# A change to a kernel

A Trainium2 kernel in raw Bass. Each change is traced through the code before it is run; then its result is given, and at the end why.

## The inputs

From the reference program:

~~~python
D_MODEL = 1024
BATCH = 1
SEQ = 1024
DEPTH = 1
N_MIXERS = 2
N_A_LAYERS = (DEPTH + N_MIXERS - 1) // N_MIXERS
N_B_LAYERS = DEPTH // N_MIXERS
A_HEADS = D_MODEL // 128
A_HEAD_DIM = 128
A_V_DIM = 128
Q_RANK = 256
KV_RANK = 256
IDX_HEADS = 8
IDX_DIM = 64
TOPK_MAX = 256
Q_BLOCK = 128
A_IN = Q_RANK + KV_RANK + IDX_DIM + IDX_HEADS
NUM_BUCKETS = 32
MAX_DISTANCE = 128
G_HEADS = 4
G_KD = D_MODEL // 2
G_VD = D_MODEL
G_DK = G_KD // G_HEADS
G_DV = G_VD // G_HEADS
G_RANK = 16
GATE_TAU = 16.0
CHUNK = 64
B_IN = 2 * G_KD + 2 * G_VD + G_RANK
D_FF = 2816
CONV_WIDTH = 3
EPS = 1e-6
N_META = 16
HEAD_DIM = 64
ATTN_HEADS = (D_MODEL // 2) // HEAD_DIM
KV_HEADS = 2
GQA_GROUP = ATTN_HEADS // KV_HEADS
ATTN_WIDTH = ATTN_HEADS * HEAD_DIM
KV_WIDTH = KV_HEADS * HEAD_DIM
LRU_WIDTH = D_MODEL // 2
LRU_BLOCKS = 8
LRU_BLOCK = LRU_WIDTH // LRU_BLOCKS
LRU_C = 8.0
CONV_WIDTH_2 = 4
WINDOW = 128
BLOCK = 128
PAD = BLOCK - N_META
MIX_WIDTH = ATTN_WIDTH + LRU_WIDTH
NEG = -1e30
def setup_inputs(seed=0):
    out = dict(first_inputs(seed))
    for name, value in second_inputs(seed + 1).items():
        if name != "x":
            out[name + "_2"] = value
    return out
def setup_inputs(seed=0):
    import zlib
    import numpy as np
    out = dict(_drawn_inputs(seed))
    spreads = {}
    factors = {'rel_bias': 3.861,
     'a_g_cq': 3.954,
     'g_mix': 2.908,
     'f_conv_b': 4.479,
     'b_a_2': 45.091,
     'b_x_2': 22.216,
     'attn_sinks_2': 8.0}
    for name, (base, spread) in spreads.items():
        noise = np.random.default_rng([zlib.crc32(name.encode()), seed]).standard_normal(out[name].shape)
        drawn = base * np.exp(spread * noise) if base else spread * noise
        out[name] = __import__('jax').numpy.asarray(drawn.astype(out[name].dtype))
    for name, factor in factors.items():
        out[name] = (out[name] * factor).astype(out[name].dtype)
    return out
~~~

## The kernel

This version passes the check below. Parts that the changes do not touch are left out, as marked.

~~~python
from contextlib import ExitStack
from math import ceil, log
import numpy as np
import concourse.bass as bass
from concourse import mybir
P = 128
F32 = mybir.dt.float32
F32R = mybir.dt.float32r
I32 = mybir.dt.int32
ALU = mybir.AluOpType
ACT = mybir.ActivationFunctionType
AX = mybir.AxisListType
D, T = 1024, 1024
KT = D // P
# ... lines 15 to 116 left out
def select_keys(c, d, score, mask, heads, latent):
# ... lines 118 to 132 left out
    with ExitStack() as st:
# ... lines 134 to 136 left out
        names = ("count", "goal", "took", "step", "step_up", "pos", "neg", "sgn", "up", "down", "final", "above", "keep",
# ... lines 138 to 149 left out
        with nc.Block() as block:
# ... lines 151 to 273 left out
            def _(pool):
# ... lines 275 to 279 left out
                def factor(name, mask, high, low):
                    then(nc.gpsimd.tensor_scalar(s[name][:, :], s[mask][:, :], high - low, low, ALU.mult, ALU.add))
                def next_pair(i):
                    then(nc.gpsimd.tensor_tensor(raised[i % 2][:, :], cand[i % 2][:, :], s["up"][:, :], ALU.mult))
# ... lines 284 to 294 left out
                for qt in range(FIRST_SCORED):
                    then(nc.gpsimd.memset(at(mask, qt), 0.0))
                    part = mask[:, mask_at(qt) + qt * P:mask_at(qt + 1)]
                    then(nc.gpsimd.affine_select(out=part, in_=part, compare_op=ALU.is_ge, fill=FAR, base=0,
# ... lines 299 to 304 left out
                factor("step_up", "pos", 0.25, -0.125)
                factor("step", "pos", 0.125, -0.25)
                for i, e in enumerate(EXPS + [None], 1):
                    high, low = (1.5, 0.75) if e is None else (2.0 ** e, 2.0 ** -e)
                    factor("up", "pos", high, low)
                    factor("down", "neg", high, low)
# ... lines 311 to 348 left out
    def product(self, nc, n, x_hi, x_lo, bank=None):
# ... lines 350 to 385 left out
def front(c, d, work, first, idx):
# ... lines 387 to 431 left out
    A, B, C, S = pair
    flat = lambda t: t[:, :, :].rearrange("p a b -> p (a b)")
    both = lambda ap: ap.rearrange("p (a b) -> p a b", a=2)
    cols = lambda j: slice(j * P, (j + 1) * P)
# ... lines 436 to 462 left out
    with st, nc.Block() as block:
# ... lines 464 to 529 left out
        def _(pe):
            def total(of, src, to, need, count):
                pe.wait_ge(need, count)
                for j in range(QT):
                    mm = nc.tensor.matmul(to[:, j:j + 1], src[:, cols(j)], c.ones[:, 0:1], start=True, stop=True)
                mm.then_inc(totals, 1)
            def spread(i, to):
                pe.wait_ge(inverted, i + 1)
                for j in range(QT):
                    mm = nc.tensor.matmul(flat(to)[:, cols(j)], rstd[:, 8 * i + j:8 * i + j + 1].to_broadcast([P, P]),
                                          c.ident[:, :], start=True, stop=True)
                mm.then_inc(spread_s, 1)
            def first_products(k, f):
                for ch in range(2):
                    s = slice(ch * 512, ch * 512 + 512)
                    mm = three_products(nc, pair[f][:, ch, :], w1_hi[:, k, cols(f)], w1_lo[:, k, cols(f)],
                                        x_hi[:, k, s], x_lo[:, k, s], k == 0, k == KT - 1)
                return mm
            def bias_products(fs, of, to):
                for i, f in enumerate(fs):
                    mm = nc.tensor.matmul(to[:, i:i + 1], of[:, cols(i)], c.ones[:, 0:1], start=True, stop=True)
                mm.then_inc(biased, 1)
            def kv_products(f, to, chs, k0=0, k1=KT):
                for k in range(k0, k1):
                    if f == 0 and k % (KT // 2) == 0:
                        pe.wait_ge(w2_lo_s, k // (KT // 2) + 1)
                    for ch in chs:
                        s = slice(ch * 512, ch * 512 + 512)
                        mm = three_products(nc, to[:, ch, :], w2_hi[:, k, cols(f)], w2_lo[:, k, cols(f)],
# ... lines 559 to 561 left out
            def query(h):
# ... lines 563 to 568 left out
                for k in range(2):
                    if h == 0:
                        pe.wait_ge(cq_lo_s, k + 1)
                    for ch in range(2):
                        s = slice(ch * 512, ch * 512 + 512)
                        at = cols(2 * h + k)
# ... lines 575 to 577 left out
            def dot(n):
# ... lines 579 to 592 left out
                head = q[:, h, cols(qt)]
# ... lines 594 to 621 left out
            for qt in range(QT):
                mm = nc.tensor.transpose(B[:, 1, 8 * qt:8 * qt + 8], key[64:72, cols(qt)], c.ident[64:72, 64:72])
# ... lines 624 to 1164 left out
class Units:
    def __init__(self, n_up, sizes, down_order, pool_until):
        self.n_up, self.sizes, self.down_order, self.pool_until = n_up, sizes, down_order, pool_until
        self.up = [(x, i) for x in range(EARLY) for i in (P1, P2)]
        self.up += [(x, i) for x in range(n_up) for i in range(7) if x >= EARLY or i > P2]
        self.first_down = len(self.up)
# ... lines 1171 to 1177 left out
        self.all = self.up + self.down
# ... lines 1179 to 1197 left out
def mixer_out_ffn(c, d, work, xs, first_out):
# ... lines 1199 to 1204 left out
    with ExitStack() as st:
# ... lines 1206 to 1216 left out
        wo23 = [tuple(at(f"wo{n}_{part}", SLOT(0) + 8 * KB * n + 4 * KB * i, [P, KT * P], F32R)
                      for i, part in enumerate(("hi", "lo"))) for n in range(2)]
# ... lines 1219 to 1245 left out
        root, rstd, root_f, scale, scale2, part, last = (c.sb(st, n, [P, KT]) for n in (
            "root", "rstd", "root_f", "scale", "scale2", "scaled_sum", "rstd_out"))
        with ExitStack() as early:
            up = [c.ps(early, f"up{i}", [P, 2, 512]) for i in range(2)]
# ... lines 1250 to 1262 left out
        bank = lambda n: up[n % 4 // 2][:, n % 2, :]
# ... lines 1264 to 1269 left out
        def w_parts(n):
            return (first_hi[n], first_lo[n]) if n < 2 else (w_hi[n % 3], w_lo[n % 3])
        EARLY_AT = ((0, 0), (0, 0), (0, 1), (1, 0), (1, 1), (0, 0), (0, 1), (1, 0))
        def source(n):
            w, i = units.all[n]
            if i in (P1, P2) and w < EARLY:
                buffer, f = EARLY_AT[w]
                whole = raw[buffer][:, f, :] if w else first_raw[:, :]
                return whole[:, 0:512] if i == P1 else whole[:, 512:1024]
            t = raw[w % 2] if w < PAIRS else raws[units.place[w][1]]
            row, lo = {P1: (0, 0), P2: (0, 512), P7: (1, 0), P6: (1, 0), P5: (0, 0), P3: (0, 512), P4: (1, 512)}[i]
            return t[:, row, lo:lo + 512]
        def buffer_of(w):
            return w % 2 if w < PAIRS else units.place[w][1]
        def early_loads(w, f):
            return sum(at == (w % 2, f) for at in EARLY_AT[1:])
        def loads_before(w, f):
            if w < PAIRS:
                return w // 2 + 1 + early_loads(w, f)
            q, j = units.place[w]
            in_down = sum(size > j for size in SIZES_2[:q + 1])
            return in_down + (PAIRS // 2 + early_loads(j, f) if j < 2 else 0)
        def step_of(n):
            w, i = units.all[n]
            return 7 * units.place[w][0] + i
        wo_loaded = [c.sem(f"wo_loaded{i}") for i in range(2)]
        m_hi_s, m_lo_s, wo_hi_s, wo_lo_s, wo_done, wo_free, sq_added = (c.sem(n) for n in (
            "m_hi", "m_lo", "wo_hi", "wo_lo", "wo_done", "wo_free", "square_added"))
        totals, rooted, inverted, spread_s, mixed, h_s, u_hi_s, u_s, h_squared, h_added, h_total = (c.sem(n) for n in (
            "totals", "rooted", "inverted", "spread", "mix_scaled", "h_done", "u_hi", "u_lo", "h_squared", "h_added",
            "h_totals"))
        kept, back = c.sem("x_kept"), c.sem("x_back")
        p2_kept = [c.sem(f"p2_kept{x}") for x in range(EARLY)]
        p2_back = [c.sem(f"p2_back{i}") for i in range(2)]
        first_loaded = c.sem("first_w_loaded")
        raw_s = [[c.sem(f"w{j}_{f}_loaded") for f in range(2)] for j in range(len(raws))]
        w_hi_s, pool_lo, dve_lo, sums = (c.sem(n) for n in ("w_hi", "w_lo_pool", "w_lo_dve", "w_sums"))
        t12_s, full_s, diff_s, t_hi_s, t_lo_s = (c.sem(n) for n in (
            "x12_scaled", "t_full", "x_diff", "t_hi", "t_lo"))
        done, p_s, u2_s, y_s, c11_s, c22_s, c12_s, c21_s, v_s, act_r, act_g, g_s, t_s = (c.sem(n) for n in (
            "unit_done", "p_copied", "u2", "y", "c11", "c22", "c12", "c21", "u2_p7", "relu_act", "gate_act", "gate_dve",
            "gate_sums"))
        spilled = [c.sem(f"spilled{i}") for i in range(2)]
        g_loaded = [c.sem(f"gate_loaded{i}") for i in range(4)]
        gate_hi_s, gate_lo_s, act_sum, dve_sum, joined = (c.sem(n) for n in (
            "gate_hi", "gate_lo", "sum_started", "sum_added", "sums_joined"))
        end_o_loaded, end_o_hi_s, end_o_lo_s, end_g_loaded, end_g_hi_s, end_g_lo_s = (c.sem(n) for n in (
            "end_o_loaded", "end_o_hi", "end_o_lo", "end_g_loaded", "end_g_hi", "end_g_lo"))
        down_s, added = c.sem("down_done"), c.sem("down_added")
        f_rooted, f_scaled, y_squared, y_added, y_total, y_weighed, y_rooted, y_inverted, y_spread, y_scaled = (
            c.sem(n) for n in ("f_rooted", "f_scaled", "y_squared", "y_added", "y_total", "y_weighed", "y_rooted",
                               "y_inverted", "y_spread", "y_scaled"))
        out_pool, out_dve, stored = c.sem("out_pool"), c.sem("out_dve"), c.sem("stored")
        PIECES = (slice(0, 512), slice(512, 768), slice(768, 1024))
        cols = [slice(p.start // P, p.stop // P) for p in PIECES]
        piece_sum = [piece[0][:, 0:512], piece[1][:, 0:256], None]
# ... lines 1326 to 1333 stand in the diff
            return KT + KK_ORDER.index(k) + 1
        def wo_parts(n):
            return wo23[n - 2] if n in (2, 3) else (o_hi[n % 2], o_lo[n % 2])
        def buffer_free(n):
            return n - 3 if n in (4, 5) else n - 1
        def sums_before(n):
            return 7 * (n // KT) + n % KT
        with nc.Block() as block:
            @block.sync
            def _(sp):
                def load_wo(n):
                    if n >= 4:
                        sp.wait_ge(wo_lo_s, n - 3)
                    sp.dma_start(o_raw[n % 2][:, :], d["w_out_2"][n % KT]).then_inc(wo_loaded[n % 2], 16)
                def load_up(x, f):
                    sp.dma_start(raw[x % 2][:, f, :], d["w_ff1"][2 * x + f]).then_inc(raw_s[x % 2][f], 16)
                def load_down(q, j, f):
                    sp.dma_start(raws[j][:, f, :], d["w_ff2"][2 * units.pairs[q][j] + f]).then_inc(raw_s[j][f], 16)
                def load_gate(b):
                    w, i = units.all[UP + b]
                    if b >= 4:
                        sp.wait_ge(gate_lo_s, b - 3)
                    q, j = units.place[w]
                    if i == P1:
                        sp.wait_ge(spilled[(w - PAIRS) % 2], 16 * SPILLS * ((w - PAIRS) // 2 + 1))
                    at_block = BLOCK[i] * 512
                    sp.dma_start(gate_raw[b % 4][:, :], d["gates"][w - PAIRS][:, at_block:at_block + 512])\
                        .then_inc(g_loaded[b % 4], 16)
                for n in range(2, 4):
                    load_wo(n)
                sp.dma_start(first_raw[:, :], d["w_ff1"][0]).then_inc(first_loaded, 16)
                for n in range(4, N):
                    load_wo(n)
                sp.wait_ge(wo_lo_s, N - 2)
                def load_early(x):
                    buffer, f = EARLY_AT[x]
                    sp.dma_start(raw[buffer][:, f, :], d["w_ff1"][2 * x]).then_inc(raw_s[buffer][f], 16)
                def keep_p2(x):
                    sp.wait_ge(p_s, 2 * x + 2)
                    sp.dma_start(d["p2_keep"][x], early_p2[x]).then_inc(p2_kept[x], 16)
                def bring_p2(x):
                    if x >= 2:
                        sp.wait_ge(spilled[x % 2], 16 * SPILLS * (x // 2))
                    sp.dma_start(blk(x, 0), d["p2_keep"][x]).then_inc(p2_back[x % 2], 16)
                load_early(1)
                load_early(2)
                sp.wait_ge(wo_done, N - 1)
                load_early(3)
                sp.wait_ge(wo_done, N)
                load_early(4)
                keep_p2(0)
                sp.wait_ge(pool_lo, units.low[3])
                load_early(5)
                keep_p2(1)
# ... lines 1388 to 1501 left out
            def _(pe):
# ... lines 1503 to 1580 left out
                    hi, lo = w_parts(n)
                    bank_free(x, i)
                    weights_ready(n)
                    for kk in range(HALF):
                        if x == 0:
                            pe.wait_ge(t_lo_s, HALF * (P7, P6, P5, P3, P4).index(i) + kk + 1)
                        mm = three_products(nc, UP_BANK[i], hi[:, col4[kk]], lo[:, col4[kk]], b_hi[i][:, kk, :],
                                            b_lo[i][:, kk, :], kk == 0, kk == HALF - 1)
                    mm.then_inc(done, 1)
                def set_free(s):
                    if s == 0:
                        pe.wait_ge(p_s, EARLY + PAIRS)
                        pe.wait_ge(c11_s, PAIRS)
                        pe.wait_ge(u2_s, PAIRS)
                        pe.wait_ge(y_s, PAIRS)
                    elif s == 1:
                        pe.wait_ge(v_s, PAIRS)
                        pe.wait_ge(c21_s, PAIRS)
                        pe.wait_ge(c12_s, PAIRS)
                        pe.wait_ge(f_rooted, 1)
                    elif s < 9:
                        pe.wait_ge(act_sum, s - 1)
                    else:
                        pe.wait_ge(dve_sum, s - 8)
                def down_unit(n):
                    w, i = units.all[n]
                    b, s = n - UP, step_of(n)
                    (q, j), g = units.place[w], b % 4
                    hi, lo = w_parts(n)
                    if j == 0:
                        set_free(s)
                    weights_ready(n)
                    pe.wait_ge(gate_lo_s, b + 1)
                    for t in range(HALF):
                        mm = three_products(nc, sets[s % 2][:, t, :], hi[:, col4[t]], lo[:, col4[t]], gate_hi[g][:, :],
                                            gate_lo[g][:, :], j == 0, j == SIZES_2[q] - 1)
                    mm.then_inc(done, 1)
                def last_down(q, t):
                    m, h = KT * q + t, t // HALF
                    if m < 4:
                        pe.wait_ge(dve_sum, 7 * ENDS - 1)
                    else:
                        pe.wait_ge(added, m - 3)
                    for j in range(2):
                        w = slice((j * HALF + t % HALF) * P, (j * HALF + t % HALF + 1) * P)
                        mm = three_products(nc, ring(m)[:, 0:wide[q]], end_o_hi[h][:, w], end_o_lo[h][:, w],
                                            g_hi[j][:, PIECES[q]], g_lo[j][:, PIECES[q]], j == 0, j == 1)
                    mm.then_inc(down_s, 1)
                def sum_y(q):
                    pe.wait_ge(y_added, 7 * (q + 1))
                    for j in range(wide[q] // P):
                        mm = nc.tensor.matmul(y_total_at[q][:, j:j + 1], piece_sum[q][:, j * P:(j + 1) * P],
                                              c.ones[:, 0:1], start=True, stop=True)
                    mm.then_inc(y_total, 1)
# ... lines 1635 to 1641 stand in the diff
                    pe.wait_ge(y_inverted, q + 1)
                    if q == 2:
                        pe.wait_ge(added, 2 * KT + 5)
                    for j in range(wide[q] // P):
                        n = cols[q].start + j
                        mm = nc.tensor.matmul(y_spread_at[q][:, j * P:(j + 1) * P],
                                              last[:, n:n + 1].to_broadcast([P, P]), c.ident[:, :], start=True,
                                              stop=True)
                    mm.then_inc(y_spread, 1)
                for k in range(KT):
                    pe.wait_ge(m_lo_s, k + 1)
                    for n in range(2):
                        mm = mixer_step(n, k)
                        if k == KT - 1:
                            mm.then_inc(wo_done, 1)
                for n in range(2, KT):
                    mixer(n)
                pe.wait_ge(m_lo_s, N)
                mixer(KT)
                sum_squares(0)
                mixer(KT + 1)
                spread(0)
                for n in range(KT + 2, N):
                    mixer(n)
                early_product(0, 0, HALF)
                sum_squares(1)
                early_product(1, 0, 2)
                spread(1)
                early_product(1, 2, HALF)
                for n in range(2, 2 * EARLY):
                    early_product(n, 0, HALF)
                    if n == 8:
                        sum_h(0, acc[0])
                for n in range(2 * EARLY, UP):
                    up_unit(n)
                    if n == units.at[(13, P7)]:
                        sum_h(1, work[:, 0, span[1]])
                for n in range(UP, ALL):
                    down_unit(n)
                pe.wait_ge(end_o_lo_s, 2)
                pe.wait_ge(end_g_lo_s, 2)
                for t in range(KT):
                    last_down(0, t)
                for q in (1, 2):
                    for t in range(KT):
                        if q == 2 and t == 4:
                            spread_y(0)
# ... lines 1689 to 1699 stand in the diff
                def split(a, k):
                    nc.scalar.copy(x_hi[a][:, k, :], work[:, k, META + 512 * a:META + 512 * (a + 1)])\
                        .then_inc(m_hi_s, 1)
                def weights_wo(n):
                    act.wait_ge(wo_loaded[n % 2], 16 * (n // 2))
                    if n >= 4:
                        act.wait_ge(wo_done, buffer_free(n))
                    nc.scalar.copy(wo_parts(n)[0][:, :], o_raw[n % 2][:, :]).then_inc(wo_hi_s, 1)
                def mixed_out(n):
                    a, k = n // KT, n % KT
                    act.wait_ge(wo_done, n + 1)
                    if n == 0:
                        act.wait_ge(m_lo_s, N)
                    nc.scalar.copy(work[:, k, span[a]], bank(n))
                    if k and sums_before(n - 2) > 0:
                        act.wait_ge(sq_added, sums_before(n - 2))
                    nc.scalar.activation(sq[n % 2] if k else acc[a][:, :], bank(n), ACT.Square).then_inc(wo_free, 1)
                def take_root(a):
                    act.wait_ge(totals, a + 1)
                    nc.scalar.activation(root[:, 4 * a:4 * a + 4], out[1][:, 1, 4 * a:4 * a + 4], ACT.Sqrt,
                                         bias=c.eps[:, 0:1], scale=1.0 / D).then_inc(rooted, 1)
                def u_high(k):
                    act.wait_ge(h_s, k + 1)
                    if k >= HALF:
                        act.wait_ge(pool_lo, 2)
                    nc.scalar.activation(b_hi[k // HALF][:, k % HALF, :], tok(k, span[0]), ACT.Identity,
                                         scale=c.col("g_pre_ffn", k)).then_inc(u_hi_s, 1)
                    nc.scalar.activation(work[:, k, span[0]], tok(k, span[0]), ACT.Square).then_inc(h_squared, 1)
                def weights_high(n):
                    w, i = units.all[n]
                    if n >= 5:
                        act.wait_ge(done, n - 2)
                    elif n > 2:
                        act.wait_ge(wo_done, N)
                    if i in (P1, P2) and w < EARLY:
                        if w == 0:
                            act.wait_ge(first_loaded, 16)
                        else:
                            buffer, f = EARLY_AT[w]
                            act.wait_ge(raw_s[buffer][f], 16 * EARLY_AT[1:w + 1].count((buffer, f)))
                    elif i == P4:
                        act.wait_ge(raw_s[buffer_of(w)][1], 16 * loads_before(w, 1))
                    elif i in RAW_KIND:
                        act.wait_ge(raw_s[buffer_of(w)][0], 16 * loads_before(w, 0))
                    else:
                        act.wait_ge(sums, units.combined[n])
                    nc.scalar.copy(w_parts(n)[0][:, :], source(n)).then_inc(w_hi_s, 1)
                def early_out(n):
                    x, i = units.all[n]
                    act.wait_ge(done, n + 1)
                    if i == P1:
                        act.wait_ge(h_added, 7)
                        nc.scalar.copy(early_p1[x], bank(n)).then_inc(p_s, 1)
                    else:
# ... lines 1754 to 1927 left out
                def y_square(q, t):
                    m = KT * q + t
                    act.wait_ge(added, m + 1)
                    if q == 2:
                        to = end_square[t]
# ... lines 1933 to 1940 left out
                def y_root(q):
                    act.wait_ge(y_weighed, q + 1)
                    nc.scalar.activation(root[:, cols[q]], part[:, cols[q]], ACT.Sqrt, bias=c.eps[:, 0:1],
# ... lines 1944 to 1953 left out
            def _(dve):
# ... lines 1955 to 2234 left out
                weights_low(18)
                weights_sum(19)
                for n in range(17, ALL):
                    if n - 1 < UP:
                        unit_out(*units.all[n - 1])
                    w, i = units.all[n]
                    if n + 2 < UP:
                        if not units.on_pool(n + 2):
                            weights_low(n + 2)
                        if n + 3 in units.combined:
                            weights_sum(n + 3)
                        if n + 3 == UP:
                            gate_low(0)
                    else:
                        if n + 3 in units.combined:
                            weights_sum(n + 3)
                        if n + 3 < ALL:
                            gate_low(n + 3 - UP)
                        if n + 2 < ALL:
                            weights_low(n + 2)
                    if n >= UP:
                        q, j = units.place[w]
                        if j == 0 and 7 < step_of(n) <= 7 * ENDS:
                            s = step_of(n) - 1
                            add_sum(s % 7, s // 7, total[s % 7][:, :, :])
                        elif q == ENDS:
                            last_group(i, j)
                    for k in range(1, KT):
                        if n == units.at[(5 + k, P7)]:
                            add_h(1, k)
                    if n == units.at[(15, P7)]:
                        dve.wait_ge(f_rooted, 1)
                        nc.vector.reciprocal(rstd[:, :], root_f[:, :]).then_inc(f_scaled, 1)
                        dve.wait_ge(f_scaled, 1)
                        nc.vector.tensor_tensor(scale[:, :], rstd[:, :], rstd[:, :], ALU.mult).then_inc(f_scaled, 1)
                        dve.wait_ge(f_scaled, 2)
                        nc.vector.tensor_tensor(scale2[:, :], scale[:, :], scale[:, :], ALU.mult).then_inc(f_scaled, 1)
                dve.wait_ge(f_scaled, 3)
                dve.wait_ge(joined, JOINS)
                add_sum(P4, ENDS, TO[P4])
                dve.wait_ge(dve_sum, 7 * ENDS)
                def last_add(q, t):
                    m = KT * q + t
                    dve.wait_ge(down_s, m + 1)
                    to = work[:, t, PIECES[q]]
                    nc.vector.tensor_tensor(to, ring(m)[:, 0:wide[q]], to, ALU.add).then_inc(added, 1)
                def y_sum(q, t):
                    dve.wait_ge(y_squared, KT * q + t + 1)
                    if 7 * q + t > 1:
                        dve.wait_ge(y_added, 7 * q + t - 1)
                    nc.vector.tensor_tensor(piece_sum[q], piece_sum[q], end_sqs[t % 2][:, 0:wide[q]], ALU.add)\
                        .then_inc(y_added, 1)
                def weigh(q):
# ... lines 2288 to 2293 stand in the diff
                    dve.wait_ge(f_scaled, 3 + q + 1)
                    nc.vector.tensor_tensor(last[:, cols[q]], part[:, cols[q]], scale[:, cols[q]], ALU.mult)\
                        .then_inc(y_inverted, 1)
                def scale_y(q, k):
                    dve.wait_ge(y_spread, q + 1)
                    w = work[:, k, PIECES[q]]
                    nc.vector.scalar_tensor_tensor(w, w, c.col("g_post_ffn", k), y_spread_at[q], ALU.mult, ALU.mult)\
                        .then_inc(y_scaled, 1)
                for q in range(2):
                    for t in range(KT):
                        last_add(q, t)
                        if t > 1:
                            y_sum(q, t - 1)
                        elif t == 0 and q:
                            y_sum(q - 1, KT - 1)
                        if q and t == 6:
                            weigh(0)
                invert_y(0)
                last_add(2, 0)
                y_sum(1, KT - 1)
                for t in range(1, KT):
                    last_add(2, t)
                    if t == 6:
                        weigh(1)
# ... lines 2318 to 2330 stand in the diff
                    scale_y(2, k)
                    dve.wait_ge(y_scaled, 2 * KT + k + 1)
                    x = tok(k, PIECES[2])
                    nc.vector.tensor_tensor(x, work[:, k, PIECES[2]], x, ALU.add).then_inc(out_dve, 1)
                dve.wait_ge(out_dve, KT)
def shift_conv(nc, dve, out, src, width, taps, bias, sem, count):
    n = len(taps)
    nc.vector.tensor_scalar(out[:, 0:width], src[:, 0:width], taps[n - 1], bias, ALU.mult, ALU.add).then_inc(sem, 1)
    for back in range(1, n):
        dve.wait_ge(sem, count + back)
        nc.vector.scalar_tensor_tensor(out[:, back:width], src[:, 0:width - back], taps[n - 1 - back],
                                       out[:, back:width], ALU.mult, ALU.add).then_inc(sem, 1)
class RecurrentTiles:
    def __init__(self, places):
        temps, parts = places.lru_temps, places.lru_parts
        self.xc = [temps[:, i, :] for i in range(2)]
        self.r, self.gi, self.a, self.th = (temps[:, i, :] for i in range(2, 6))
        self.xc_hi, self.xc_lo = (parts[:, i, :] for i in range(2))
MIX_TILES = (6, 7, 8, 9, 10, 11, 12, 13, 4, 5, 0, 1, 2, 3)
XR, YR, KV, Q = range(0, 4), range(4, 8), range(8, 10), range(10, 14)
class Places:
    def __init__(self, c):
        KB = 1024
        self.c = c
        at = self.at
        SLOT = lambda s: 28 * KB + 8 * KB * s
        self.SLOT = SLOT
        HALF = KT // 2
        self.o_raw = [at(f"wo1_raw{i}", 4 * KB * i, [P, KT * P]) for i in range(2)]
        self.o_hi = [at(f"wo1_hi{i}", 8 * KB + 4 * KB * i, [P, KT * P], F32R) for i in range(2)]
        self.o_lo = [at(f"wo1_lo{i}", 16 * KB + 4 * KB * i, [P, KT * P], F32R) for i in range(2)]
        self.wo23 = [tuple(at(f"wo1_{n}_{part}", SLOT(0) + 8 * KB * n + 4 * KB * i, [P, KT * P], F32R)
                           for i, part in enumerate(("hi", "lo"))) for n in range(2)]
        self.raw = [at(f"f_raw{i}", 8 * KB * i, [P, 2, KT * P]) for i in range(2)]
        self.w_hi = [at(f"f_w_hi{i}", 16 * KB + 4 * KB * i, [P, 512], F32R) for i in range(3)]
        self.w_lo = [at(f"f_w_lo{i}", 18 * KB + 4 * KB * i, [P, 512], F32R) for i in range(3)]
        self.first_raw = at("f_first_raw", SLOT(2), [P, KT * P])
        self.meta_sq = at("meta_squares", SLOT(3), [P, KT, META])
        self.first_hi = [at(f"f_first_hi{i}", SLOT(4) + 4 * KB * i, [P, 512], F32R) for i in range(2)]
        self.first_lo = [at(f"f_first_lo{i}", SLOT(4) + 4 * KB * i + 2 * KB, [P, 512], F32R) for i in range(2)]
        self.sq = [at(f"f_square{i}", SLOT(5) + 2 * KB * i, [P, 512]) for i in range(2)]
        self.acc = [at(f"f_square_sum{a}", SLOT(5) + 4 * KB + 2 * KB * a, [P, 512]) for a in range(2)]
        B_HI = {P1: 0, P2: 2, P3: 4, P5: 6, P6: 8, P7: 10, P4: 12}
        self.b_hi = {i: at(f"f_hi{i}", SLOT(s), [P, HALF, 512], F32R) for i, s in B_HI.items()}
        self.b_lo = {i: at(f"f_lo{i}", SLOT(s + 1), [P, HALF, 512], F32R) for i, s in B_HI.items()}
        self.full = {i: at(f"f_full{i}", SLOT(B_HI[i] + 1), [P, HALF, 512]) for i in (P5, P6, P7, P4)}
        self.x_hi = [at(f"o_hi{a}", SLOT(6 + 4 * a), [P, KT, 512], F32R) for a in range(2)]
        self.x_lo = [at(f"o_lo{a}", SLOT(8 + 4 * a), [P, KT, 512], F32R) for a in range(2)]
        self.down_raw = [at(f"f_down_raw{i}", SLOT(s), [P, 2, KT * P]) for i, s in enumerate((0, 2, 8, 7))]
        self.gate_raw = [at(f"f_gate_raw{i}", SLOT(1) + 2 * KB * i, [P, 512]) for i in range(4)]
        self.gate_hi = [at(f"f_gate_hi{i}", SLOT(10) + 4 * KB * i, [P, 512], F32R) for i in range(4)]
        self.gate_lo = [at(f"f_gate_lo{i}", SLOT(10) + 4 * KB * i + 2 * KB, [P, 512], F32R) for i in range(4)]
        self.total = {i: at(f"f_total{i}", SLOT(s), [P, HALF, 512]) for i, s in ((P1, 12), (P5, 4), (P6, 6), (P7, 9))}
        self.end_o_hi = [at(f"f_end_o_hi{h}", SLOT(0) + 4 * KB * h, [P, KT * P], F32R) for h in range(2)]
# ... lines 2385 to 2400 left out
        self.both = at("row_scale", BOTH, [P, T2])
# ... lines 2402 to 2416 left out
def middle(c, d, work, xs, mixer, places, wo_raw):
# ... lines 2418 to 2426 left out
    with ExitStack() as st:
# ... lines 2428 to 2434 left out
        z_hi, z_lo, both, first_scale = pl.z_hi, pl.z_lo, pl.both, pl.first_scale
# ... lines 2436 to 2446 left out
        bank = lambda n: banks[:, n % 4, :]
# ... lines 2448 to 2566 left out
        with nc.Block() as block:
# ... lines 2568 to 3359 left out
            def _(dve):
# ... lines 3361 to 3809 left out
                def rescale(t):
                    dve.wait_ge(scales_s, 2)
                    dve.wait_ge(padded, 4)
                    dve.wait_ge(xr_raw, t + 1)
                    nc.vector.tensor_tensor(work[:, t, :], work[:, t, :], both[:, :], ALU.mult).then_inc(xr_scaled, 1)
# ... lines 3815 to 3830 left out
                def gated_input(t):
                    dve.wait_ge(gate_free, 2 * CH2 * (t + 1))
                    nc.vector.tensor_tensor(lru.gi[:, :], lru.gi[:, :], lru.xc[t % 2][:, :], ALU.mult)\
                        .then_inc(gated_s, 1)
                def factor(t):
                    dve.wait_ge(exp_s, 2 * t + 2)
                    nc.vector.tensor_tensor(lru.r[:, :], lru.a[:, :], lru.a[:, :], ALU.mult).then_inc(square_s, 1)
                    dve.wait_ge(square_s, t + 1)
                    nc.vector.scalar_tensor_tensor(lru.th[:, :], lru.r[:, :], 1.0, lru.th[:, :], ALU.add, ALU.mult)\
                        .then_inc(th_s, 1)
                def state(t):
                    dve.wait_ge(root_s, t + 1)
                    dve.wait_ge(gated_s, t + 1)
                    nc.vector.tensor_tensor(lru.th[:, :], lru.gi[:, :], lru.th[:, :], ALU.mult).then_inc(u_s, 1)
                    dve.wait_ge(u_s, t + 1)
                    nc.vector.tensor_tensor_scan(work[:, t, :], lru.a[:, :], lru.th[:, :], 0.0, ALU.mult, ALU.add)\
                        .then_inc(state_s, 1)
                def gate_branch(t):
                    evacuate(YR[t], work[:, LRU_T + t, :]).then_inc(yr_used, 1)
                def recurred(t):
                    tokens = slice(META, META + T)
                    dve.wait_ge(gelu_y, t + 1)
                    dve.wait_ge(state_s, t + 1)
                    nc.vector.tensor_tensor(work[:, LRU_T + t, tokens], work[:, LRU_T + t, tokens],
                                            work[:, t, tokens], ALU.mult).then_inc(rec_s, 1)
                def keys_values(j):
                    dve.wait_ge(rec_s, j + 1)
                    evacuate(KV[j], work[:, j, :]).then_inc(kv_used, 1)
                def queries(i):
                    if i < 2:
                        dve.wait_ge(rec_s, 3 + i)
                    else:
                        dve.wait_ge(q_lo_s, i - 1)
                    evacuate(Q[i], work[:, 2 + i % 2, :]).then_inc(q_used, 1)
                def query_lo(i):
                    dve.wait_ge(q_hi_s, i + 1)
                    nc.vector.tensor_tensor(q_lo[:, i, :], work[:, 2 + i % 2, :], f32(q_hi[:, i, :]), ALU.subtract)\
                        .then_inc(q_lo_s, 1)
                def normalize(k):
                    dve.wait_ge(scales_s, 4)
                    x = xs[:, k, META:META + T]
                    nc.vector.scalar_tensor_tensor(x, x, c.col("g_final", k), first_scale[:, :], ALU.mult, ALU.mult)\
                        .then_inc(normed, 1)
                last_add(0)
                meta_low()
                for m in range(1, N):
                    last_add(m)
                    u_low(m - 1)
                u_low(N - 1)
                lambdas()
                for i in range(2 * N):
                    f_add(i)
                row_scales()
                decays()
                rescale(0)
                convolve_2(0)
                conv_lo(0)
# ... lines 3888 to 3914 stand in the diff
                for j in range(2):
                    keys_values(j)
                for k in range(HALF):
                    normalize(k)
                queries(0)
                query_lo(0)
                queries(1)
                query_lo(1)
                for k in range(HALF, KT):
                    normalize(k)
                for i in range(2, 4):
                    queries(i)
                    query_lo(i)
                dve.wait_ge(q_lo_s, 4)
                dve.wait_ge(normed, KT)
    return q_hi, q_lo
def window_attention(c, q_hi, q_lo, kv, o, first_out):
    nc = c.nc
    NB, FRONT = QT + 1, P - META
    QC = META
    NEG = -1e30 / HD2 ** -0.5
    UNITS, AHEAD, PROBS = 2 * QT, 2, 4
    with ExitStack() as st:
        k_hi = [c.sb(st, f"k_hi{g}", [P, NB * P], F32R) for g in range(KV2)]
        k_lo = [c.sb(st, f"k_lo{g}", [P, NB * P], F32R) for g in range(KV2)]
        v_rows = c.sb(st, "v_rows", [P, NB, P])
        v_pad = c.sb(st, "v_pad", [P, P])
        masks = [c.sb(st, f"mask{i}", [P, 2 * P]) for i in range(2)]
        prob = [c.sb(st, f"wprob{i}", [P, 4, 2 * P]) for i in range(PROBS)]
        pt = [c.sb(st, f"wpt{i}", [P, 4 * P]) for i in range(2)]
        top, neg_top, total, sink_m, sink_e, den, inv = (c.sb(st, n, [P, 4 * UNITS]) for n in (
            "wtop", "wneg", "wtotal", "sink_m", "sink_e", "den", "winv"))
        s_ps = [c.ps(st, f"ws{i}", [P, 2, 2 * P]) for i in range(4)]
        def logits_at(n, half):
            return s_ps[2 * (n // 2 % 2) + half][:, n % 2, :]
        t_ps = [c.ps(st, f"wt{i}", [P, 4 * P]) for i in range(2)]
        o_ps = [c.ps(st, f"wo{i}", [P, 8 * P // 2]) for i in range(2)]
        own_rows = lambda i: slice(HD2 * (i % 2), HD2 * (i % 2 + 1))
        MID = 3 * P
        FIRST, REST = slice(FRONT, MID), slice(MID, NB * P)
        tokens = lambda s: slice(s.start - FRONT, s.stop - FRONT)
        V_COPIES, MASKED = -(-NB // 4), (4, 7)
        prep, khi_s, kown_s, klo_s, kcopy_s, vpad_s, vt_s, v_s = (c.sem(n) for n in (
            "w_prep", "k_hi_other", "k_hi", "k_lo", "k_lo_copied", "v_padded", "v_turned", "v_copied"))
        s_s, top_s, neg_s, exp_s, sum_s, prob_s, t_s, pt_s, pv_s, out_s = (c.sem(n) for n in (
            "w_logits", "w_top", "w_neg", "w_exp", "w_sum", "w_prob", "w_turned", "w_pt", "w_pv",
            "w_out"))
        k, v = kv[:, 0, :], kv[:, 1, :]
        first_out.signals()
        with nc.Block() as block:
            @block.sync
            def _(sp):
                first_out.sync(sp)
            @block.gpsimd
# ... lines 3969 to 4102 left out
            def _(dve):
# ... lines 4104 to 4107 left out
                def key_low(g, cols, count):
                    dve.wait_ge(kown_s, count)
                    hp = slice(HD2 * g, HD2 * (g + 1))
                    nc.vector.tensor_tensor(k_lo[g][hp, cols], k[hp, tokens(cols)], f32(k_hi[g][hp, cols]),
# ... lines 4112 to 4115 left out
                def logits(m):
                    i, cols = m // 2, slice(4 * m, 4 * m + 4)
# ... lines 4118 to 4129 left out
                    nc.vector.tensor_scalar(neg_top[:, cols], top[:, cols], -1.0, None, ALU.mult).then_inc(neg_s, 1)
                    nc.vector.tensor_tensor(sink_m[:, cols], sinks, top[:, cols], ALU.subtract).then_inc(neg_s, 1)
                def normalize(m):
                    cols = slice(4 * m, 4 * m + 4)
                    dve.wait_ge(exp_s, 5 * (m + 1))
                    nc.vector.tensor_tensor(den[:, cols], total[:, cols], sink_e[:, cols], ALU.add).then_inc(sum_s, 1)
                    dve.wait_ge(sum_s, 2 * m + 1)
                    nc.vector.reciprocal(inv[:, cols], den[:, cols]).then_inc(sum_s, 1)
# ... lines 4138 to 4183 left out
def lay_out(a):
# ... lines 4185 to 4199 left out
    for g, name in enumerate(("w_a_2", "w_x_2")):
        for t in range(LRU_T):
            for b in range(2):
                part = slice(64 * b, 64 * (b + 1))
                gates[part, g, t, part] = a[name][0, 2 * t + b]
# ... lines 4205 to 4253 left out
~~~

## The check

Each version is built for the chip and then run in the instruction-level simulator with its race detector on. The run must end, and the outputs must be finite and agree with the reference within bounds. A version can fail by a data race, a semaphore race, a deadlock, NaN or inf, wrong values, a read of memory that it has not written, or a refusal by the build. The simulator fills memory that was never written with NaN and refuses most reads of bytes that still belong to an earlier tile.

## Change 1, to the kernel above

~~~diff
--- before.py
+++ after.py
@@ -1326,8 +1326,8 @@
         wide = [p.stop - p.start for p in PIECES]
         y_spread_at = [up[1][:, 0, 0:512], up[1][:, 1, 0:256], out[0][:, 0, 0:256]]
         end_square = [(end_sq if t < HALF else end_more)[:, t % HALF * 256:(t % HALF + 1) * 256] for t in range(KT)]
-        y_total_at = [up[0][:, 1, 0:4], up[0][:, 1, 4:6],
-                      up[0][:, :, 8:9].rearrange("p a b -> p (a b)")]
+        y_total_at = [up[0][:, 1, 0:4], up[0][:, 1, 4:6]]
+        y_last_at = [up[0][:, 0, 8:9], up[1][:, 1, 256:257]]
         KK_ORDER = [k + 4 * o for k in range(HALF) for o in range(2)]
         JOINS, SPILLS = 7, 2
         def h_count(k):
@@ -1635,7 +1635,7 @@
                 def sum_last(t):
                     pe.wait_ge(y_squared, 2 * KT + t + 1)
                     for j in range(2):
-                        mm = nc.tensor.matmul(y_total_at[2][:, j:j + 1], end_square[t][:, j * P:(j + 1) * P],
+                        mm = nc.tensor.matmul(y_last_at[j], end_square[t][:, j * P:(j + 1) * P],
                                               c.ones[:, 0:1], start=t == 0, stop=t == KT - 1)
                     return mm
                 def spread_y(q):
@@ -1689,11 +1689,12 @@
                         if t == 5:
                             sum_y(q - 1)
                         last_down(q, t)
-                spread_y(1)
-                pe.wait_ge(y_weighed, 2)
-                for t in range(KT):
+                        if q == 2 and t >= 3:
+                            sum_last(t - 3)
+                for t in range(KT - 3, KT):
                     mm = sum_last(t)
                 mm.then_inc(y_total, 1)
+                spread_y(1)
                 spread_y(2)
             @block.scalar
             def _(act):
@@ -2288,6 +2289,12 @@
                     dve.wait_ge(y_total, q + 1)
                     nc.vector.tensor_tensor(part[:, cols[q]], y_total_at[q], scale2[:, cols[q]], ALU.mult)\
                         .then_inc(y_weighed, 1)
+                def weigh_last():
+                    dve.wait_ge(y_total, 3)
+                    for j in range(2):
+                        n = cols[2].start + j
+                        op = nc.vector.tensor_tensor(part[:, n:n + 1], y_last_at[j], scale2[:, n:n + 1], ALU.mult)
+                    op.then_inc(y_weighed, 1)
                 def invert_y(q):
                     dve.wait_ge(y_rooted, q + 1)
                     nc.vector.reciprocal(part[:, cols[q]], root[:, cols[q]]).then_inc(f_scaled, 1)
@@ -2318,13 +2325,13 @@
                     if t >= 4:
                         scale_y(0, t - 4)
                 invert_y(1)
-                for k in range(4, 7):
+                for k in range(4, 6):
                     scale_y(0, k)
-                weigh(2)
+                weigh_last()
+                scale_y(0, 6)
                 scale_y(0, 7)
-                scale_y(1, 0)
                 invert_y(2)
-                for k in range(1, KT):
+                for k in range(KT):
                     scale_y(1, k)
                 dve.wait_ge(back, 16 * KT)
                 for k in range(KT):
@@ -3888,27 +3895,27 @@
                 rescale(1)
                 convolve_2(1)
                 evacuate(XR[3], work[:, 3, :]).then_inc(xr_used, 1)
-                rescale(2)
                 gate_branch(0)
                 gated_input(0)
                 conv_lo(1)
+                factor(0)
+                rescale(2)
+                state(0)
                 convolve_2(2)
-                factor(0)
-                state(0)
                 conv_lo(2)
+                gated_input(1)
+                factor(1)
                 gate_branch(1)
-                gated_input(1)
+                state(1)
                 convolve_2(3)
-                factor(1)
-                state(1)
                 conv_lo(3)
-                gate_branch(2)
                 gated_input(2)
                 factor(2)
+                gate_branch(2)
                 state(2)
-                gate_branch(3)
                 gated_input(3)
                 factor(3)
+                gate_branch(3)
                 state(3)
                 for t in range(LRU_T):
                     recurred(t)
~~~

### Trace

1. Hunks in order.
 - a: `y_total_at` keeps two entries. New `y_last_at` is column 8 of `up[0]` bank 0 and column 256 of `up[1]` bank 1.
 - b: `sum_last` writes `y_last_at[j]`.
 - c: PE interleaves `sum_last(t - 3)` with `last_down(2, t)`, drops `pe.wait_ge(y_weighed, 2)`, and moves `spread_y(1)` after the sums.
 - d: new DVE `weigh_last`, with two multiplies and one `y_weighed` increment.
 - e: DVE tail reorders `weigh_last`, `scale_y(0, 6..7)`, `scale_y(1, 0)` and `invert_y(2)`.
 - f: DVE order in `middle` changes for `rescale(2)`, `factor`, `state`, `convolve_2` and `gate_branch`.

2. Shapes and legality (a, b, d). `c.ps(early, f"up{i}", [P, 2, 512])` in fp32 gives 4096 bytes per partition, two 2 KiB banks. `up[0][:, 0, 8:9]` and `up[1][:, 1, 256:257]` are each [128, 1] and in range. Each matmul writes one bank. Each `weigh_last` multiply has one PSUM input and one SBUF input (`scale2`), with an SBUF output. All legal. `y_total_at[2]` has no remaining user in the printed code: `sum_y` and `weigh` run for q = 0 and 1 only.

3. Accumulation groups (b, c). Can another start clear the bits of an open group?
 - The two groups run from t = 0 to t = 7, in `up[0]` bank 0 and `up[1]` bank 1.
 - While they are open, PE also issues `spread_y(0)` into `up[1][:, 0, 0:512]` (`up[1]` bank 0) and `sum_y(1)` into `up[0][:, 1, 4:6]` (`up[0]` bank 1). Both are other banks.
 - `last_down` writes `ring(m)`, whose definition is not printed. `spread_y(2)` waits for `added` to reach 21 before it writes `out[0][:, 0, ...]`, which is consistent with a ring in `out`.
 - The Trainium skill's PSUM page says a `first_mm` clears its whole bank on the written quadrants, only there. On the printed lines the groups stay intact.
 - `spread_y(1)`, which does write `up[1]` bank 1, now follows the last `sum_last`, so it cuts no open sum. It clears bits, not data, and column 256 keeps its value.

4. Counts and progress on PE (c).
 - First trip, q = 2, t = 3: `last_down` m = 19 waits `added` 16. Then `sum_last(0)` waits `y_squared` 17, which needs `added` 17, that is `last_add(2, 0)` and `down_s` 17, already issued.
 - Middle, t = 5: `sum_y(1)` waits `y_added` 14, supplied by `y_sum(1, 7)` just after `last_add(2, 0)`. `sum_last(2)` waits `y_squared` 19.
 - Last, t = 7: m = 23 waits `added` 20, and `sum_last(4)` waits `y_squared` 21. Then `sum_last(5..7)` wait 22 to 24.
 - `weigh(1)` on DVE follows `last_add(2, 6)`, needing `down_s` 23. PE reaches that after `sum_last(2)`, which needs only squares of t up to 2.
 - A cycle would need ACT to place `y_root(1)` before those squares. ACT's calling order is left out. No cycle appears in the printed lines.
 - `y_total` goes 1, 2, then 3 from the last `mm`. `weigh_last` waits 3, which agrees.

5. What did the removed wait cover? Formerly, `y_total_at[2]` had column 8 in `up[0]` bank 1, while `weigh(1)` read columns 4:6 of that same bank. The bytes were disjoint, yet PE waited `y_weighed` 2 before writing. The wait kept PE's write away from DVE's read of that bank. The new sums no longer touch `up[0]` bank 1, so this conflict is gone and dropping the wait is justified for `sum_last`.

6. Does the new place for the second sum create the same conflict elsewhere?
 - `y_spread_at[1]` is `up[1][:, 1, 0:256]`; `y_last_at[1]` is `up[1][:, 1, 256:257]`. Both are `up[1]` bank 1, on all four quadrants.
 - DVE reads the latter in `weigh_last` at j = 1, after `dve.wait_ge(y_total, 3)`.
 - PE writes the former in `spread_y(1)`, issued straight after `mm.then_inc(y_total, 1)`. Its only wait for q = 1 is `pe.wait_ge(y_inverted, q + 1)`, value 2.
 - `y_inverted` 2 comes from `invert_y(1)`. DVE issues that before `scale_y(0, 4)`, `scale_y(0, 5)` and `weigh_last`. So the value does not imply that `weigh_last` has run.
 - The other direction: `weigh_last` waits `y_total` 3, incremented before `spread_y(1)`, so it does not imply that `spread_y(1)` is finished.
 - Neither access is ordered against the other. If `y_total` reaches 3 after `invert_y(1)` and DVE is already waiting, both start together.

7. Could a later wait close step 6? `y_weighed` 3 is followed by `y_root(2)` and `invert_y(2)`, giving `y_inverted` 3; only `spread_y(2)` waits for that. DVE's wait on `y_spread` 2 is inside `scale_y(1, 0)`, now after `invert_y(2)` and after the read. No line holds `spread_y(1)` behind the read. The PSUM page says that a TensorE write and a VectorE read of one bank and quadrant collide even at disjoint columns, and that the hardware does not arbitrate. This is an unordered PSUM bank conflict.

8. Typical timing: two `scale_y` calls lie between `invert_y(1)` and `weigh_last`, and `spread_y(1)` has only two 128-column matmuls. They may miss each other in time, but missing is not an order, and the conflict remains.

9. `weigh_last` (d): only the second multiply increments. `part` columns 6 and 7 are consumed after `y_weighed` 3. The PSUM page calls the VectorE queue strict FIFO, and the increment is attached to the later engine instruction. The passing `mixed_out` uses the same form on ACT. No suspicion stronger than step 6 arises here.

10. Tail order (e): `y_scaled` still counts (0, 0..7), (1, 0..7), then (2, k), in that order, so its totals agree. `invert_y(2)` waits `f_scaled` 6; its own reciprocal makes that, after those of q = 0 and 1.

11. `middle` (f):
 - `gated_input(0)` reads `xc[0]` before `convolve_2(2)` rewrites it. `gated_input(1)` reads `xc[1]` before `convolve_2(3)`.
 - `factor(t)` precedes `state(t)`, so `square_s`, `th_s`, `u_s` and `state_s` keep their order. `rescale(2)` precedes `convolve_2(2)`.
 - `factor(1)` now precedes `gate_branch(1)`, and `state(0)` precedes `convolve_2(2)`. A cycle would need ACT or PE to require those later steps first. Those streams are left out, so nothing is concluded.

12. Weighing: values and counts hold on the printed lines. The fault is step 6: `spread_y(1)` writes `up[1]` bank 1 with nothing ordering it against DVE's read of column 256 there. The forecast is that the race detector reports this bank conflict. A deadlock through the unseen ACT or PE orders is a weaker possibility.

Verdict before the run: it fails with a data race (chance of passing: 17 in 100).

### Result

The version failed with a data race.

~~~text
PsumBankConflict: PSUM bank conflict (core 0): DVE READ(up1_838) and the earlier PE WRITE(up1_838) both use PSUM bank 3, partitions 0-31, and nothing orders them: the earlier instruction is PE instruction #9943 and engine DVE is only synchronized with PE instructions through #9941.
Prior Instruction I-19521 :  PE Matmult out=[dt.float32@up1_838_set+640:[[1024, 128], [1, 128]]] in=[dt.float32@ident_1_set:[[128, 128], [1, 128]], dt.float32@rstd_out_836_set+5:[[8, 128], [0, 128]]] start_tensor_calc=True stop_tensor_calc=True tile_size=(128, 128) tile_position=(0, 0)  update:S[y_spread_937]++1
Current Instruction I-22813 : DVE TensorTensor out=[dt.float32@scaled_sum_835_set+7:[[8, 128], [1, 1]]] in=[dt.float32@up1_838_set+768:[[1024, 128], [1, 1]], dt.float32@scale2_834_set+7:[[8, 128], [1, 1]]] op=AluOpType.mult  update:S[y_weighed_934]++1
~~~

## Trying a fix

Step 6 found it: `up1_set+768` is `y_last_at[1]`, read by `weigh_last`; `up1_set+640` is the second matmul of `spread_y(1)`, PE #9943, beyond DVE's #9941. PE needs `y_weighed` 3 first; `y_last_at[0]`'s bank has no later printed writer.

~~~diff
--- before.py
+++ after.py
@@ -1695,4 +1695,5 @@
                     mm = sum_last(t)
                 mm.then_inc(y_total, 1)
+                pe.wait_ge(y_weighed, 3)
                 spread_y(1)
                 spread_y(2)
~~~

`y_weighed` reaches 3 on completion of the j = 1 read, so `spread_y(1)` writes only afterwards. `weigh_last` needs `y_total` 3, issued before the new wait, and `scale_y(0, ...)` needs only `y_spread` 1; the first `y_spread` 2 wait comes after `invert_y(2)`. No printed cycle appears. The remaining risk is a left-out ACT or Pool order, or a later fault that the stopped run hid. Chance of passing: 88 in 100.

The patched version passed the check.

The run confirms that `pe.wait_ge(y_weighed, 3)` ends the reported conflict and brings no deadlock in the simulator; the patched version was not run on a chip. The patch cures the fault. It gives up any overlap of `spread_y(1)` with `weigh_last`, and keeps the interleaved sums. Issuing `spread_y(1)` before `sum_last(0)` would also order it, through `y_total` 3, but at the cost of that interleaving. No run tested a hunk alone.

## Why change 1 failed

The message and the Trainium skill's PSUM page give the deciding rule: a TensorE write and a VectorE read of one bank and quadrant collide if they run at the same time, even at disjoint columns, so something must order them.

Before the change, the old `y_total_at[2]` lay wholly in `up[0]`, away from `up[1]`. PE also issued `spread_y(1)` before the last sums, so `y_total` 3 came after it. The change gave up both protections.

On a chip (not run), overlap would raise `PSUM_COLLISION` and mostly give wrong reads.

The trace in hindsight. The forecast of a bank conflict was right. Steps 6 and 7 decided it and hold: `y_inverted` 2 does not imply `weigh_last`, and no later wait orders the pair.

Step 3 rested on the unprinted `ring`, step 4 on ACT's left-out calling order, step 11 on left-out PE and ACT streams, and step 8 on a timing guess. The patched version keeps the interleaved sums, the new tail and the `middle` order, so the deadlock doubts of steps 4 and 11 are settled for the simulator only.

To carry over. When a change moves a small PSUM sum, list every PE write to its new bank in the same quadrants, whatever the columns, and check that each is ordered against the VectorE or ScalarE read, in one direction or the other. A producer's count reached before a later PE write does not order that write.
